# A change to a kernel

A Trainium2 kernel in raw Bass. Each change is traced through the code before it is run; then its result is given, and at the end why.

## The inputs

From the reference program:

~~~python
D_MODEL = 1024
BATCH = 1
SEQ = 256
DEPTH = 4
DEC_BATCH = 8
DEC_SEQ = 16
PAST_LEN = 128
CHUNK = 64
N_META = 16
N_MIXERS = 3
N_A = (DEPTH + N_MIXERS - 1) // N_MIXERS
N_B = (DEPTH + N_MIXERS - 2) // N_MIXERS
N_C = DEPTH // N_MIXERS
N_HEADS = 16
N_KV_HEADS = 4
HEAD_DIM = D_MODEL // N_HEADS
GROUP = N_HEADS // N_KV_HEADS
IDX_HEADS = 8
IDX_DIM = 64
TOP_K_MAX = 256
Q_BLOCK = 128
NEG_INF = -1e30
N_BUCKETS = 32
MAX_DISTANCE = 128
D_RNN = D_MODEL
LRU_BLOCKS = 4
LRU_BLOCK = D_RNN // LRU_BLOCKS
CONV_B = 4
LRU_C = 8.0
CONV_C = 3
D_FF = -(-8 * D_MODEL // (3 * 256)) * 256
RMS_EPS = 1e-6
kernel_name = "hybrid_dsa_rglru_shortconv_stream_step"
~~~

The reference program's inputs, by name, type and shape:

~~~text
x_prompt: float32 [1, 256, 1024]
x_sample: float32 [8, 16, 1024]
cache_k: float32 [2, 8, 128, 4, 64]
cache_v: float32 [2, 8, 128, 4, 64]
cache_kidx: float32 [2, 8, 128, 64]
state_h: float32 [1, 8, 1024]
state_conv_b: float32 [1, 8, 3, 1024]
state_conv_c: float32 [1, 8, 2, 1024]
meta_tokens: float32 [16, 1024]
rel_bias: float32 [32, 16]
norm_mix: float32 [4, 1024]
norm_ffn: float32 [4, 1024]
norm_final: float32 [1024]
a_wq: float32 [2, 1024, 1024]
a_wk: float32 [2, 1024, 256]
a_wv: float32 [2, 1024, 256]
a_wo: float32 [2, 1024, 1024]
a_wiq: float32 [2, 1024, 512]
a_wik: float32 [2, 1024, 64]
a_wiw: float32 [2, 1024, 8]
b_wy: float32 [1, 1024, 1024]
b_by: float32 [1, 1024]
b_wx: float32 [1, 1024, 1024]
b_bx: float32 [1, 1024]
b_conv_w: float32 [1, 4, 1024]
b_conv_b: float32 [1, 1024]
b_wr: float32 [1, 4, 256, 256]
b_br: float32 [1, 1024]
b_wi: float32 [1, 4, 256, 256]
b_bi: float32 [1, 1024]
b_lam: float32 [1, 1024]
b_wo: float32 [1, 1024, 1024]
b_bo: float32 [1, 1024]
c_win: float32 [1, 1024, 3072]
c_conv_w: float32 [1, 3, 1024]
c_wo: float32 [1, 1024, 1024]
f_wg: float32 [4, 1024, 2816]
f_wu: float32 [4, 1024, 2816]
f_wd: float32 [4, 2816, 1024]
~~~

## The kernel

This version passes the check below. Parts that the changes do not touch are left out, as marked.

~~~python
from contextlib import ExitStack
import numpy as np
import concourse.bass as bass
from concourse import mybir
F32 = mybir.dt.float32
F32R = mybir.dt.float32r
BF16 = mybir.dt.bfloat16
ALU = mybir.AluOpType
ACT = mybir.ActivationFunctionType
D = 1024
CH = D // 128
META, SEQ = 16, 256
NP_TOK = META + SEQ
NB, NQ, PAST = 8, 16, 128
T = NP_TOK + NB * NQ
# ... lines 16 to 18 left out
HEADS, KVH, HD = 16, 4, 64
# ... lines 20 to 22 left out
KEYS_S = PAST + NQ
KEYS_A = META + 2 * CHUNK
KEYS_B = NP_TOK
# ... lines 26 to 29 left out
REL = NP_TOK - 1
# ... lines 31 to 46 left out
    return k, sum(1 for kd, _ in REC[:k] if kd != "g")
# ... lines 48 to 53 left out
BUCKET_FROM = [0, 1, 2, 3, 4, 5, 6, 7, 8, 12, 16, 23, 32, 46, 64, 91]
def bucket_runs():
    ends = BUCKET_FROM[1:] + [REL + 1]
    runs = []
    for b, (lo, hi) in enumerate(zip(BUCKET_FROM, ends)):
        runs.append((REL - hi + 1, hi - lo, b))
        if b and lo < 128:
            runs.append((REL + lo, min(hi, 128) - lo, 16 + b))
    return runs
XC_P, XC_S = 3 + NP_TOK, 3 + NQ
XCW = XC_P + NB * XC_S
CC_P, CC_S = 2 + NP_TOK, 2 + NQ
# ... lines 66 to 68 left out
def core_groups(a):
    groups = []
    for gp in range(2):
        for t, r0 in ((0, 0), (0, 2), (1, 0), (1, 2)) if gp == 0 else ((0, 0), (1, 0), (0, 2), (1, 2)):
            groups.append([("prompt", gp, (t, gi, r)) for r in (r0, r0 + 1) for gi in range(2)])
        for half in range(2):
            groups.append([("sample", gp, 4 * half + b) for b in range(4)])
        if a == 0:
            groups.append([("meta", gp, 0)])
    return groups
GROUPS = [core_groups(a) for a in range(2)]
ITEMS = [[it for g in GROUPS[a] for it in g] for a in range(2)]
N_IT = [len(i) for i in ITEMS]
IB = [0, N_IT[0]]
# ... lines 83 to 88 stand in the diff
    at, k = [], 0
# ... lines 90 to 104 stand in the diff
def slot_of(a, n):
# ... lines 106 to 113 stand in the diff
        for its in GROUPS[a]:
            kind, of, what = its[0]
            if of != gp:
                continue
            if kind == "prompt":
                og.append((k + what[0], what[2] == 2))
                k += 2 if what[0] and what[2] else 0
            else:
                og.append((k, True))
                k += 1
    return og, k
OUT, N_OUT = zip(*[out_groups(a) for a in range(2)])
OB = [0, N_OUT[0]]
LAG_NORM, LAG_TURN, LAG_COPY, LAG_PV, LAG_HI, LAG_LO = 1, 3, 4, 5, 6, 7
WO_TAIL = 9
Q_LATE = 8
def dense_steps(a):
    half = N_IT[a] // 2
    steps = [[] for _ in range(N_IT[a] + LAG_PV + 1)]
    for b in range(32):
        steps[b * (half + Q_LATE) // 32].append((b // 8, b % 8))
    first, last = half + Q_LATE, N_IT[a] + LAG_PV - 1
# ... lines 136 to 142 left out
def program(nc, w_all, x_t, params, consts, rel_t, st_b, st_h, st_c, ck_t, cki_t, cv,
            y_t, k_t, v_t, ki_t, h_o, cb_o, cc_o):
    ctx = ExitStack()
    with ctx:
        cursor = [nc.sbuf_base if not callable(nc.sbuf_base) else nc.sbuf_base()]
        cursor[0] = (cursor[0] + 63) // 64 * 64
        def at(name, shape, dt, offset):
            return nc.alloc_sbuf_tensor_at(name, shape, dt, offset=offset)
# ... lines 151 to 153 left out
        def sb(name, shape, dt=F32):
            t = at(name, shape, dt, cursor[0])
            cursor[0] += size(shape, dt)
            return t
        class Region:
            def __init__(self, start, nbytes):
                self.at, self.end = start, start + nbytes
            def sb(self, name, shape, dt=F32):
                t = at(name, shape, dt, self.at)
                self.at += size(shape, dt)
                assert self.at <= self.end, (name, self.at - self.end)
                return t
        def sem(name):
            return ctx.enter_context(nc.semaphore(name))
        x = sb("x", [128, CH, T])
        ra = cursor[0]
        a_hi, a_lo = sb("a_hi", [128, CH, T], F32R), sb("a_lo", [128, CH, T], F32R)
        rb = cursor[0]
        b_hi, b_lo = sb("b_hi", [128, CH, T], F32R), sb("b_lo", [128, CH, T], F32R)
        buf_bytes = cursor[0] - rb
        raw = sb("raw", [128, RING, 1024])
# ... lines 175 to 181 stand in the diff
        cst = sb("cst", [128, NCONST])
        ones = sb("ones", [128, 128])
        ident_b = sb("ident_b", [128, 128], BF16)
        warm = sb("warm", [128, 16])
# ... lines 186 to 192 left out
        small = sb("small", [128, 12, CH])
        kiw = sb("kiw", [128, T])
        mask = [sb("mask_a", [128, KEYS_A], BF16), sb("mask_b", [128, KEYS_B], BF16),
                sb("mask_s", [128, KEYS_S + PAD_S], BF16)]
        fin = sb("fin", [128, 8])
        few = [sb(f"few{n}", [128, 128]) for n in range(2)]
        top8 = sb("top8", [128, 3, 8])
        w_tok = sb("w_tok", [128, 3, IH])
        rel_sb = sb("rel_sb", [16, 32])
        rel_row = sb("rel_row", [16, RELW])
        rh = cursor[0]
# ... lines 204 to 209 stand in the diff
        kz = R.sb("kz", [128, 2, 2, NP_TOK])
        k_s = R.sb("k_s", [128, NB, 2, KEYS_S])
        v_tok = R.sb("v_tok", [128, 5, 256])
        v_c = R.sb("v_c", [128, NB, 256])
        bias_p = R.sb("bias_p", [128, HEADS, NP_TOK])
        bias_s = R.sb("bias_s", [128, 2, KEYS_S])
        bias_m = R.sb("bias_m", [128, 2, META])
        rk = R.at
        ki_s = R.sb("ki_s", [128, NB, KEYS_S])
        few_t = [at(f"few_t{n}", [128, 512], F32, rk + 2048 * n) for n in range(2)]
        work = [R.sb("work_a", [128, KEYS_A]), R.sb("work_b", [128, KEYS_B]), R.sb("work_s", [128, KEYS_S + PAD_S])]
        R = Region(rb, buf_bytes)
        v_f = R.sb("v_f", [128, 2, T])
        qi_t = R.sb("qi_t", [128, 4, SEQ])
        qi_blk = R.sb("qi_blk", [128, NB, 128])
        kiz = R.sb("kiz", [128, 2, NP_TOK])
        NR = 4
        relu_p = [R.sb(f"relu_p{n}", [128, 2 * KEYS_A]) for n in range(NR)]
        relu_s = [R.sb(f"relu_s{n}", [128, KEYS_S]) for n in range(2)]
        w_blk = R.sb("w_blk", [128, NB, 128])
        w_exp = R.sb("w_exp", [128, 128])
        half_b, pt_bytes = CH * T * 2, 2 * 512 * 4
        assert pt_bytes <= half_b
        full_b = size([128, CH, T], F32)
        pt = [[at("pt00", [128, 2, 512], F32, rb + half_b), at("pt01", [128, 2, 512], F32, rb + full_b + half_b)],
              [at("pt10", [128, 2, 512], F32, ra), at("pt11", [128, 2, 512], F32, ra + pt_bytes)]]
        R = Region(rtemp, 4 * T * 4)
        NL = 5
        lg = [R.sb(f"lg{n}", [128, NP_TOK]) for n in range(NL)]
        nmx = R.sb("nmx", [128, 8])
        esum = R.sb("esum", [128, 8])
        rinv = R.sb("rinv", [128, 8])
        squared = [gate_s, up_s, silu_s, hid_s, sqsum, sq, std, rstd]
        yg = at("yg", [128, CH, T], F32, ra)
        R = Region(rh, hbytes)
# ... lines 245 to 249 left out
        ti = at("ti", [128, CH, T], F32, rb)
        th = at("th", [128, CH, T], F32, rb + size([128, CH, T], F32))
        cv1 = at("cv1", [128, 2, XCW], F32, rtemp)
        h_last = small[:, 0:9, :]
        R = Region(rh, hbytes)
# ... lines 255 to 258 left out
        assert cursor[0] <= nc.sbuf_usable_end, cursor[0]
        bank = [ctx.enter_context(nc.psum_tensor(f"bank{n}", [128, 512], F32)) for n in range(8)]
# ... lines 261 to 278 left out
        in_bias = sem("in_bias")
        zeroed, ZEROED = sem("zeroed"), 7 + NL
# ... lines 281 to 292 left out
        sc_done = sem("sc_done")
        relu_done = sem("relu_done")
        summed = sem("summed")
        wsum_done = sem("wsum_done")
# ... lines 297 to 307 stand in the diff
        gelu_ready, xb_ready = sem("gelu_ready"), sem("xb_ready")
        rows_set, tap_ready = sem("rows_set"), sem("tap_ready")
        xc_fed = sem("xc_fed")
        gate_out = sem("gate_out")
# ... lines 312 to 322 left out
        def width(item):
            kind, _, what = item
            return (KEYS_A, KEYS_B)[what[0]] if kind == "prompt" else KEYS_S if kind == "sample" else META
        def turned(item):
            kind, _, what = item
            if kind == "prompt":
                return [META, META + 128] if what[0] else [META]
            return [0]
        def dense_bank(a, k):
            return bank[(TILE0[LAYER_OF_A[a]] + 13 + k % 2) % 4]
# ... lines 333 to 343 stand in the diff
            return bank[4 + m] if m < 4 else bank[(t0 + 16 + m) % 4]
        def aff(i, k, c):
            return c if i is None else i * k + c
        C0 = [0, 0, 0, META]
        n = 0
        FED = []
        for l in range(DEPTH):
# ... lines 351 to 362 left out
            FED.append(f)
        FIRST0 = [0, 4, 8, 8]
        OUTS = [6, 6 + 2, 6 + 2 + 1, 6 + 2 + 1 + 6]
        def out_views(a, g, dst):
            kind, gp, what = GROUPS[a][g][0]
            ps = bank[6 + OUT[a][g][0] % 2]
            rows = [slice(0, 64), slice(64, 128)]
# ... lines 370 to 380 left out
        def backwards(v):
            n = v.shape[-1]
            return bass.AP(v.tensor, offset=v.offset + n - 1, ap=[list(v.ap[0]), [-1, n]])
        block = ctx.enter_context(nc.Block())
        @block.sync
        def _(sp):
# ... lines 387 to 398 left out
            for dst, src in ((cst, consts), (stb, st_b), (sth, st_h), (stc, st_c)):
                sp.dma_start(dst[:], src).then_inc(in_small, 16)
# ... lines 401 to 421 left out
            for m in (0, 4):
                sp.wait_ge(y_ready, m + 2)
                sp.dma_start(y_t[:, m:m + 2, :], yg[:, m:m + 2, META:T]).then_inc(y_out, 16)
            sp.wait_ge(y_out, 16 * 4)
        @block.gpsimd
        def _(pool):
            pool.memset(ones[:], 1.0).then_inc(pool_set, 1)
            pool.memset(eps_c[:], EPS).then_inc(pool_set, 1)
            def zeros_of_scores():
                for v in (w_blk, kiz, qi_blk):
                    pool.memset(v[:], 0.0).then_inc(zeroed, 1)
            def zeros_of_core():
                for v in (kz[:], q_blk[:]):
                    pool.memset(v, 0.0).then_inc(zeroed, 1)
            def zeros_of_rows(a):
                for v in lg:
                    pool.memset(v[:], 0.0).then_inc(zeroed, 1)
                pool.wait_ge(ss_done, 2 * LAYER_OF_A[a] + 1)
                pool.memset(v_p[:], 0.0).then_inc(zeroed, 1)
            def zeros_of_turned(a):
# ... lines 442 to 458 stand in the diff
                for pr in range(2):
                    pool.dma_start(bias_s[:, pr, :], bass.AP(scratch.tensor, offset=8 * pr * RELW + RELW - 1 - (REL - PAST) - (KEYS_S - 1),
                                   ap=[[RELW, 8], [1, NQ], [1, KEYS_S]])).then_inc(in_bias, 16)
                    pool.dma_start(bias_m[:, pr, :], bass.AP(scratch.tensor, offset=8 * pr * RELW + RELW - 1 - REL - (META - 1),
                                   ap=[[RELW, 8], [1, NQ], [1, META]])).then_inc(in_bias, 16)
                pool.dma_start(v_c[:], cv[a]).then_inc(in_bias, 16)
            def load_keys(a):
                pool.dma_start(ki_s[0:64, :, 0:PAST], cki_t[a]).then_inc(in_cache, 16)
                pool.dma_start(ki_s[64:128, :, 0:PAST], cki_t[a]).then_inc(in_cache, 16)
                for pr in range(2):
                    pool.dma_start(k_s[:, :, pr, 0:PAST], ck_t[a][:, pr]).then_inc(in_cache, 16)
            def squares(n, m, tile):
                if tile is not None:
# ... lines 472 to 475 left out
                else:
                    pool.wait_ge(acc_ready, acc_count(n, m))
                    pool.tensor_tensor(sq[:], x[:, m, :], x[:, m, :], ALU.mult).then_inc(sq_ready, 1)
                    pool.wait_ge(sq_ready, acc_count(n, m) - n + 1)
                    pool.tensor_tensor(sqsum[:], sqsum[:], sq[:], ALU.add).then_inc(acc_ready, 1)
# ... lines 481 to 486 stand in the diff
                pool.wait_ge(in_small, 64)
                pool.tensor_copy(xe[:, :, XC_P:XCW].rearrange("p c (b w) -> p c b w", b=NB)[:, :, :, 0:3], stb[:]).then_inc(rows_set, 1)
                pool.wait_ge(rows_set, 2)
                def tap(m):
# ... lines 491 to 494 left out
                    pool.tensor_scalar(cv1[:, m % 2, 0:n], xe[:, m, 0:n], par[:, P_CW, m:m + 1], par[:, P_CB, m:m + 1],
                                       ALU.mult, ALU.add).then_inc(tap_ready, 1)
# ... lines 497 to 536 left out
            for l in range(DEPTH):
                if l in LAYER_OF_A:
                    a = LAYER_OF_A.index(l)
# ... lines 540 to 549 left out
                    for gi in range(2):
                        rows = slice(64 * gi, 64 * gi + 64)
                        pool.dma_start(k_t[a][rows, :, 0:NP_TOK], kz[rows, gi, :, :]).then_inc(out_sem, 16)
                    for pr in range(2):
                        pool.dma_start(k_t[a][:, pr, NP_TOK:T].rearrange("p (b q) -> p b q", b=NB),
# ... lines 555 to 561 stand in the diff
                    pool.wait_ge(conv_ready, 3 * CH)
                    pool.tensor_copy(hist_c[:], histories(ce, CC_P, CC_S, 2, 1 + NB)).then_inc(hist, 1)
                    pool.wait_ge(hist, 3)
                    pool.dma_start(cc_o, hist_c[:]).then_inc(out_sem, 16)
# ... lines 566 to 572 left out
        def _(pe):
            def unit(i, u, k, blocks, rhs, c0, ps, first, last, fed_from=None, cols=128, done=True, half=None, after=None):
# ... lines 575 to 578 left out
                for n, (b, kc) in enumerate(blocks):
                    if fed_from is not None:
# ... lines 581 to 584 left out
                    mm = pe.matmul(out, wl, hi[:, kc, c0:T], start=False, stop=(last and n == len(blocks) - 1))
                    if done and n == len(blocks) - 1:
                        mm.then_inc(unit_used, 1)
                    elif half is not None and n == len(blocks) - 1:
                        mm.then_inc(half, 1)
# ... lines 590 to 624 left out
            def attention(l, a):
# ... lines 626 to 645 left out
                for n, c in enumerate((META, META + 128, S0)):
                    mm = pe.transpose(bank[5][:, 8 * n:8 * n + 8], kiw[64:72, c:c + 128], cst[64:72, C_ID + 64:C_ID + 72])
                mm.then_inc(aux_done, 1)
# ... lines 649 to 684 left out
                def values_by_token():
# ... lines 686 to 688 left out
                    for n in range(5):
                        for ch in range(2):
                            col = 256 * (n % 2) + 128 * ch
# ... lines 692 to 695 left out
                            mm = pe.transpose(bank[5 + n // 2][:, col:col + 128], src, ident)
                    mm.then_inc(vt_done, 1)
# ... lines 698 to 705 left out
                def dense(k, b):
# ... lines 707 to 713 left out
                    else:
                        j, kc, ends, (hi, lo) = 17 + 2 * (k - 4) + b // 4, b % 4, (0, 3), (b_hi, b_lo)
# ... lines 716 to 721 left out
                    pe.matmul(out, wh, hi[:, kc, c0:T], start=(kc == ends[0]), stop=False)
                    pe.matmul(out, wh, lo[:, kc, c0:T], start=False, stop=False)
                    mm = pe.matmul(out, wl, hi[:, kc, c0:T], start=False, stop=(kc == ends[1]))
                    if b == 7:
                        mm.then_inc(unit_used, 1)
                    elif k >= 4 and b == 3:
                        mm.then_inc(half_done, 1)
                def logits(n):
                    kind, gp, what = ITEMS[a][n]
                    keys = width(ITEMS[a][n])
                    if n < 2:
                        pe.wait_ge(evacuated, t0 + 12 + n)
                    else:
                        pe.wait_ge(lg_ready, IB[a] + n - 1)
# ... lines 736 to 745 stand in the diff
                        pe.wait_ge(evacuated, t0 + 9 + 4 * gp + 4)
                        pe.matmul(ps, sel_b[:, b, :], mask[2][:, 0:KEYS_S], start=True, stop=False)
                        mm = pe.matmul(ps, q_blk[:, gp, b, :], k_s[:, b, gp, :], start=False, stop=True)
                    else:
                        for gi in range(2):
# ... lines 751 to 781 stand in the diff
                    if kind == "prompt":
                        tiles = [0, 1, 2] if what[0] else [0, 2]
                        col = 128 * what[2]
                        for i in tiles:
                            for gi in range(2):
                                v = 64 * (2 * gp + gi)
                                src = p[:, i, 256 * gi:256 * gi + 256] if i < 2 else few_t[g % 2][:, 256 * gi:256 * gi + 256]
                                mm = pe.matmul(ps[64 * gi:64 * gi + 64, col:col + 256], v_tok[:, i, v:v + 64], src,
                                               start=(i == 0), stop=(i == 2))
                    elif kind == "sample":
                        pe.wait_ge(in_bias, 96 * (a + 1))
                        for n, (_, _, b) in enumerate(GROUPS[a][g]):
                            cols = slice(SLOT_COL[n], SLOT_COL[n] + 128)
                            v = slice(128 * gp, 128 * gp + 128)
                            if n == 0:
                                pe.matmul(ps[:], v_tok[:, 3 + b // 4, v], few_t[g % 2][:], start=True, stop=False)
                            mm = pe.matmul(ps[:, cols], v_c[:, b, v], p[:, 0, cols], start=False, stop=(n == 3))
                    else:
                        mm = pe.matmul(ps[:, 0:128], v_tok[0:META, 2, 128 * gp:128 * gp + 128], p[0:META, 0, 0:128],
                                       start=True, stop=True)
                    mm.then_inc(pv_done, 1)
# ... lines 803 to 813 left out
                pe.wait_ge(lg_ready, IB[a] + N_IT[a])
# ... lines 815 to 865 left out
            for c in range(3):
                for n, v in enumerate((sqsum, gate_s)):
                    mm = pe.matmul(bank[4][:, 8 * c:8 * c + 8], v[:, META + 128 * c:META + 128 * c + 128], ones[:, 0:8],
                                   start=(n == 0), stop=(n == 1))
            mm.then_inc(ss_done, 1)
# ... lines 871 to 873 left out
            pe.matmul(bank[5][:, 0:T - META], ones[:], up_s[:, 0:T - META], start=True, stop=True).then_inc(rows_out, 1)
        @block.scalar
        def _(act):
# ... lines 877 to 879 left out
            def split(i, k, u):
# ... lines 881 to 886 left out
                nc.scalar.activation(w_hi[:, s, :], raw[:, s, :], ACT.Copy).then_inc(hi_ready, 1)
            def normed(n, m, tile, dst, g):
                if tile is not None:
                    act.wait_ge(evacuated, tile + 1)
                nc.scalar.activation(dst[:, m, :], x[:, m, :], ACT.Copy, scale=par[:, g, m:m + 1]).then_inc(xhi, 1)
# ... lines 892 to 895 left out
            def rms(n):
# ... lines 897 to 899 left out
                nc.scalar.activation(std[:], bank[4][:, 0:T], ACT.Sqrt, bias=eps_c[:], scale=1.0 / D).then_inc(std_ready, 1)
            def residual(l, u_end, tile, dst, g):
                table(ACT.Sqrt)
                for m in range(CH):
# ... lines 904 to 907 left out
                    elif g == P_NFIN:
                        act.wait_ge(evacuated, tile + m + 1)
                        nc.scalar.activation(yg[:, m, :], x[:, m, :], ACT.Copy, scale=par[:, g, m:m + 1]).then_inc(gained, 1)
# ... lines 911 to 918 left out
            def ffn(l):
# ... lines 920 to 923 left out
                with act.Fori(0, FCH // 2) as i:
                    for j in range(2):
# ... lines 926 to 930 left out
                        dst = h_hi[:, bass.ds(i * 2 + j, 1), c0:T].rearrange("p o t -> p (o t)")
                        nc.scalar.activation(dst, hid_s[:, c0:T], ACT.Copy).then_inc(hid_hi, 1)
# ... lines 933 to 935 left out
            def attention(l, a):
# ... lines 937 to 941 left out
                def relu(r):
                    act.wait_ge(sc_done, 20 * a + r + 1)
                    src = bank[6 + r % 2]
                    if r < 12:
# ... lines 946 to 948 left out
                        keys = 2 * KEYS_A if r < 4 else KEYS_B
                        dst = relu_p[s % NR][:, 0:keys]
                    else:
# ... lines 952 to 954 left out
                        keys = KEYS_S
                        dst = relu_s[b % 2][:]
                    nc.scalar.activation(dst, src[:, 0:keys], ACT.Relu).then_inc(relu_done, 1)
# ... lines 958 to 961 left out
                for j in (9, 10, 11, 12):
                    split(None, 0, u0 + j + AHEAD)
                    if j == 10 and a == 0:
                        act.wait_ge(set_up, 1)
                        nc.scalar.activation(small[:, 2, :], small[:, 1, :], ACT.Exp, scale=-1.0).then_inc(set_up, 1)
                def exp(n):
                    keys = width(ITEMS[a][n])
                    act.wait_ge(lg_ready, IB[a] + n + 1)
                    b8 = n % 8
# ... lines 971 to 1004 stand in the diff
                        act.wait_ge(out_sem, 16 * OUTS[l])
                    for src, dst in out_views(a, g, b_hi):
                        ins = nc.scalar.activation(dst, src, ACT.Copy)
                    ins.then_inc(o_hi, 1)
                start = [step_of(a, k, 0) for k in range(8)]
                for n in range(N_IT[a] + LAG_HI):
                    if 0 <= n - LAG_COPY < N_IT[a] and USE[a][n - LAG_COPY][2]:
                        copies(n - LAG_COPY)
                    for g, e in enumerate(LAST[a]):
                        if e + LAG_HI == n and OUT[a][g][1]:
                            high(g)
                    if n < N_IT[a]:
# ... lines 1017 to 1021 left out
            def recurrent(l):
                u0, t0 = UNIT0[l], TILE0[l]
                c4, nc4 = par2[:, 2, :], par2[:, 3, :]
                def gelu(m):
                    act.wait_ge(evacuated, t0 + rec_unit("y", m)[1] + 1)
                    nc.scalar.activation(y_b[:, m, :], y_b[:, m, :], ACT.Gelu_apprx_tanh, bias=par[:, P_BY, m:m + 1]).then_inc(gelu_ready, 1)
                def biased(m):
                    act.wait_ge(evacuated, t0 + rec_unit("x", m)[1] + 1)
                    for v in (xe[:, m, 3:XC_P], xe[:, m, XC_P:XCW].rearrange("p (b w) -> p b w", b=NB)[:, :, 3:XC_S]):
                        nc.scalar.activation(v, v, ACT.Identity, bias=par[:, P_BX, m:m + 1]).then_inc(xb_ready, 1)
                def high(m):
                    act.wait_ge(conv_ready, m + 1)
                    nc.scalar.activation(b_hi[:, m, :], xc[:, m, :], ACT.Copy).then_inc(conv_hi, 1)
# ... lines 1035 to 1055 left out
                def merged_high(m):
                    act.wait_ge(yh_ready, m + 1)
                    nc.scalar.activation(b_hi[:, m, :], y_b[:, m, :], ACT.Copy).then_inc(hy_hi, 1)
# ... lines 1059 to 1075 left out
            def conv(l):
                u0, t0 = UNIT0[l], TILE0[l]
                rms(2 * l)
                for m in range(CH):
# ... lines 1080 to 1082 left out
                    nc.scalar.activation(b_hi[:, m, :], hid_s[:], ACT.Copy).then_inc(conv_hi, 1)
# ... lines 1084 to 1105 left out
            nc.scalar.activation(fin[:, 0:3], bank[4][:, 0:24:8], ACT.Sqrt, bias=eps_c[:], scale=1.0 / D).then_inc(std_ready, 1)
# ... lines 1107 to 1110 left out
        def _(dve):
# ... lines 1112 to 1184 left out
            def attention(l, a):
                u0, t0 = UNIT0[l], TILE0[l]
                c0 = C0[l]
                rows = [slice(0, 64), slice(64, 128)]
# ... lines 1189 to 1198 left out
                def indexer_q(j):
# ... lines 1200 to 1203 left out
                    for par_, p in enumerate(rows):
                        c = 64 * par_ + NQ * j
                        ins = nc.vector.tensor_tensor(qi_blk[p, :, c:c + NQ], streams(ps[p, S0:T]), streams(rstd[p, S0:T]), ALU.mult)
# ... lines 1207 to 1210 left out
                for par_, p in enumerate(rows):
                    ins = nc.vector.tensor_copy(kiz[p, par_, :], bank[4][p, 0:NP_TOK])
                ins.then_inc(aux_ready, 1)
                for par_ in range(2):
                    ins = nc.vector.tensor_tensor(
# ... lines 1216 to 1225 left out
                diag = bass.AP(w_blk[:].tensor, offset=w_blk[:].offset, ap=[list(w_blk[:].ap[0]), [128 + NQ, NB], [1, NQ]])
# ... lines 1227 to 1232 left out
                def sums(r):
# ... lines 1234 to 1236 left out
                    keys = (KEYS_A, KEYS_B)[t]
                    w = work[t][:, 0:keys]
                    for n, h in enumerate(heads):
                        src = relu_p[s % NR][:, keys * n:keys * n + keys]
                        if h == 0:
                            ins = nc.vector.tensor_scalar(w, src, w_tok[:, t, 0:1], None, ALU.mult)
                        else:
                            ins = nc.vector.scalar_tensor_tensor(out=w, in0=src, scalar=w_tok[:, t, h:h + 1], in1=w,
# ... lines 1245 to 1247 left out
                    ins.then_inc(summed, 1)
# ... lines 1249 to 1255 left out
                def mask_made(t):
                    nc.vector.tensor_scalar(mask[t][:], work[t][:], TAKEN, MASKED, ALU.not_equal, ALU.mult).then_inc(masks, 1)
                def keys_out(k):
                    ps = done(5 + k)
                    if k == 0:
                        dve.wait_ge(zeroed, ZEROED * a + 4)
# ... lines 1262 to 1270 left out
                def queries_out(m, ps):
                    if m == 0:
                        dve.wait_ge(zeroed, ZEROED * a + 5)
                    gp, r = m // 4, m % 4
                    queries(q_t[:, m, :], ps[:, META - c0:S0 - c0], rstd[:, META:S0])
                    for gi, p in enumerate(rows):
# ... lines 1277 to 1279 left out
                        ins = queries(q_blk[p, gp, 0:NB, c:c + NQ], streams(ps[p, S0 - c0:T - c0]), streams(rstd[p, S0:T]))
                    ins.then_inc(evacuated, 1)
                def values_out():
                    dve.wait_ge(vt_done, a + 1)
                    nc.vector.tensor_copy(v_tok[:, 0:2, :].rearrange("p t c -> p (t c)"), bank[5][:])
                    nc.vector.tensor_copy(v_tok[:, 2:4, :].rearrange("p t c -> p (t c)"), bank[6][:])
                    nc.vector.tensor_copy(v_tok[:, 4, :], bank[7][:, 0:256]).then_inc(vt_ready, 1)
                def spread():
                    dve.wait_ge(zeroed, ZEROED * a + 6 + NL)
                    dve.wait_ge(evacuated, t0 + 9)
                    nc.vector.tensor_copy(v_p[:, :, 4:12, 0:NQ], v_f[:, :, S0:T].rearrange("p c (b q) -> p c b q", b=NB)).then_inc(v_spread, 1)
                    nc.vector.tensor_copy(v_p[:, :, 0:4, 0:META], v_f[:, :, 0:META].rearrange("p c (o q) -> p c o q", o=1)
                                          .to_broadcast([128, 2, 4, META])).then_inc(v_spread, 1)
# ... lines 1293 to 1321 left out
                for _ in range(2):
# ... lines 1323 to 1330 left out
                for _ in range(2):
# ... lines 1332 to 1334 left out
                dve.wait_ge(in_bias, 96 * (a + 1))
                dve.wait_ge(zeroed, ZEROED * a + 6 + NL)
                def reduced(n):
                    kind, gp, what = ITEMS[a][n]
                    keys = width(ITEMS[a][n])
# ... lines 1340 to 1364 stand in the diff
                        ins = nc.vector.tensor_tensor(dst, src, hi.bitcast(F32), ALU.subtract)
                    ins.then_inc(o_ready, 1)
                def half_out(m):
                    if m % 2:
                        dve.wait_ge(unit_used, u0 + 17 + m // 2 + 1)
                    else:
                        dve.wait_ge(half_done, 4 * a + m // 2 + 1)
                    xm = x[:, m, c0:T]
                    nc.vector.tensor_tensor(xm, dense_bank(a, 4 + m)[:, 0:T - c0], xm, ALU.add).then_inc(evacuated, 1)
# ... lines 1374 to 1385 stand in the diff
                                dve.wait_ge(unit_used, u0 + 13 + k + 1)
                                queries_out(4 + k, dense_bank(a, k))
# ... lines 1388 to 1394 stand in the diff
                            split(None, 0, u0 + 13 + k + AHEAD)
                    if n == 2:
                        take(1)
                    if n == 3:
# ... lines 1399 to 1405 left out
            def recurrent(l):
                u0, t0 = UNIT0[l], TILE0[l]
                rows = lambda v: v.rearrange("p (b w) -> p b w", b=NB)
                def copy_out(k, kind, m):
                    if kind == "g":
                        return
                    dve.wait_ge(unit_used, u0 + k + 1)
                    ps = bank[(t0 + rec_unit(kind, m)[1]) % 4]
                    if kind == "y":
# ... lines 1415 to 1419 left out
                def taps(m):
# ... lines 1421 to 1429 left out
                    nc.vector.scalar_tensor_tensor(out=rows(xc[:, m, S0:T]), in0=rows(xe[:, m, XC_P:XCW])[:, :, 3:XC_S], scalar=cw(3),
                                                   in1=rows(cv[:, XC_P:XCW])[:, :, 0:NQ], op0=ALU.mult, op1=ALU.add).then_inc(conv_ready, 1)
                def rest(m):
                    dve.wait_ge(th_ready, m + 1)
                    dve.wait_ge(decays, 2 * m + 1)
                    nc.vector.scalar_tensor_tensor(out=qq[:, m, :], in0=qq[:, m, :], scalar=1.0, in1=th[:, m, :],
                                                   op0=ALU.add, op1=ALU.mult).then_inc(q_ready, 1)
                def recur(m0):
                    pair = (m0, m0 + 1)
                    first = lambda m: rows(xc[:, m, S0:T])[:, :, 0]
                    for m in pair:
                        dve.wait_ge(xs_ready, m + 1)
                        nc.vector.scalar_tensor_tensor(out=xc[:, m, :], in0=ti[:, m, :], scalar=1.0, in1=xc[:, m, :],
                                                       op0=ALU.add, op1=ALU.mult).then_inc(tail, 1)
                    for n, m in enumerate(pair):
                        dve.wait_ge(h0_ready, 2 * m + 2)
                        dve.wait_ge(tail, 3 * m0 + 1 + n)
                        nc.vector.tensor_tensor(first(m), first(m), h0a[:, m, :], ALU.add).then_inc(tail, 1)
                    for n, m in enumerate(pair):
                        dve.wait_ge(tail, 3 * m0 + 3 + n)
                        nc.vector.tensor_tensor_scan(qq[:, m, :], a_r[:, m, :], xc[:, m, :], 0.0, ALU.mult, ALU.add).then_inc(tail, 1)
# ... lines 1451 to 1453 left out
                def low(m):
                    dve.wait_ge(conv_hi, m + 1)
                    nc.vector.tensor_tensor(b_lo[:, m, :], xc[:, m, :], b_hi[:, m, :].bitcast(F32), ALU.subtract).then_inc(xc_fed, 1)
# ... lines 1457 to 1471 left out
            def conv(l):
# ... lines 1473 to 1475 left out
                rows = lambda v: v.rearrange("p (b w) -> p b w", b=NB)
                for m in range(CH):
                    nc.vector.tensor_copy(rows(ce[:, m, CC_P:CCW])[:, :, 0:2], stc[:, m, :, :])
                for m in range(CH):
                    def taken(j, dst):
                        split(None, 0, u0 + 3 * m + j + AHEAD)
                        dve.wait_ge(unit_used, u0 + 3 * m + j + 1)
                        scaled(dst[:], bank[(t0 + 3 * m + j) % 4]).then_inc(evacuated, 1)
# ... lines 1484 to 1607 left out
def kernel(**inputs):
# ... lines 1609 to 1622 left out
    ins = {
# ... lines 1624 to 1635 left out
    ins = {k: np.ascontiguousarray(v) for k, v in ins.items()}
# ... lines 1637 to 1658 left out
~~~

## The check

Each version is built for the chip and then run in the instruction-level simulator with its race detector on. The run must end, and the outputs must be finite and agree with the reference within bounds. A version can fail by a data race, a semaphore race, a deadlock, NaN or inf, wrong values, a read of memory that it has not written, or a refusal by the build. The simulator fills memory that was never written with NaN and refuses most reads of bytes that still belong to an earlier tile. The race detector takes semaphore waits and drains, with what follows from them, as order. Queue order serves between TensorE's matmuls and transposes, except in the row-tile case below; on another engine it does not order a compute instruction's write after an earlier compute instruction's read, whatever the distance. It also counts as data races, when nothing orders them, two engines on one PSUM bank and 32-partition quadrant, reads included; two matmuls from different row tiles of one tiling mode into one bank and quadrant; and two Pool instructions in which different Q7 cores both read or both write the same 16 partitions, the cores being counted from each operand's start partition. A wait on an engine's compute instruction covers its earlier compute instructions. Most reads of SBUF or PSUM bytes last written under another tensor's name are refused, padding included.

## Change 1, to the kernel above

~~~diff
--- before.py
+++ after.py
@@ -83,6 +83,8 @@
 GROUP_OF = [[g for g, its in enumerate(GROUPS[a]) for _ in its] for a in range(2)]
 LAST = [[max(n for n, h in enumerate(GROUP_OF[a]) if h == g) for g in range(len(GROUPS[a]))] for a in range(2)]
 GB = [0, len(GROUPS[0])]
+PROMPT = [[n for n, it in enumerate(ITEMS[a]) if it[0] == "prompt"] for a in range(2)]
+PB = [0, len(PROMPT[0])]
 def buffer_of(a, g):
     return (g - len(GROUPS[a]) // 2 * GROUPS[a][g][0][1]) % 2
 def turn_uses(a):
@@ -90,15 +92,12 @@
     for its in GROUPS[a]:
         kind, _, what = its[0]
         for s in range(len(its)):
-            if kind == "meta":
-                at.append((k, 0, True, None))
+            if kind == "meta" or (kind == "prompt" and what[0]):
+                at.append((k, 0, True))
                 k += 1
-            elif kind == "prompt" and what[0]:
-                at.append((k, 256 * (s % 2), s % 2 == 1, k + 1 if s == 3 else None))
-                k += (0, 1, 0, 2)[s]
             else:
-                at.append((k, 128 * s, s == 3, k + 1 if s == 3 else None))
-                k += (0, 0, 0, 2)[s]
+                at.append((k, s % 2, s % 2 == 1))
+                k += s % 2
     return at, k
 USE, N_USE = zip(*[turn_uses(a) for a in range(2)])
 UB = [0, N_USE[0]]
@@ -106,8 +105,6 @@
     g = GROUP_OF[a][n]
     return n - (LAST[a][g] - len(GROUPS[a][g]) + 1)
 SLOT_COL = (0, 256, 128, 384)
-def fourth(a, k):
-    return [g for g, its in enumerate(GROUPS[a]) if len(its) == 4][k]
 def out_groups(a):
     og, k = [], 0
     for gp in range(2):
@@ -175,7 +172,8 @@
         w_hi, w_lo = sb("w_hi", [128, RING, 1024], F32R), sb("w_lo", [128, RING, 1024], F32R)
         rtemp = cursor[0]
         gate_s, up_s, silu_s, hid_s = (sb(n, [128, T]) for n in ("gate_s", "up_s", "silu_s", "hid_s"))
-        v_p = at("v_p", [128, 2, 12, 32], F32, cursor[0])
+        rsq = cursor[0]
+        v_p = at("v_p", [128, 2, 12, 32], F32, rsq)
         sq, sqsum, std, rstd = (sb(n, [128, T]) for n in ("sq", "sqsum", "std", "rstd"))
         par = sb("par", [128, NPAR, CH])
         par2 = sb("par2", [128, 5, CH])
@@ -204,6 +202,8 @@
         h_hi, h_lo = sb("h_hi", [128, FCH, T], F32R), sb("h_lo", [128, FCH, T], F32R)
         hbytes = cursor[0] - rh
         ident = cst[:, C_ID:C_ID + 128]
+        bm = [at("bm0", [128, NP_TOK], F32, rsq), at("bm1", [128, NP_TOK], F32, rsq + 1088), sb("bm2", [128, NP_TOK])]
+        diag = [at(f"diag{n}", [128, 128], F32, rsq + 2176 + 512 * n) for n in range(4)]
         R = Region(rh, hbytes)
         q_t = R.sb("q_t", [128, CH, SEQ])
         q_blk = R.sb("q_blk", [128, 2, NB + 1, 128])
@@ -297,11 +297,12 @@
         masks = sem("masks")
         vt_done, vt_ready = sem("vt_done"), sem("vt_ready")
         lg_done, lg_ready = sem("lg_done"), sem("lg_ready")
-        ex_done, pn_ready = sem("ex_done"), sem("pn_ready")
+        ex_done, diag_ready = sem("ex_done"), sem("diag_ready")
+        rinv_ready, biased_ready = sem("rinv_ready"), sem("biased_ready")
         tr_done = sem("tr_done")
         pt_copied = sem("pt_copied")
         pv_done = sem("pv_done")
-        rinv_ready, few_ready = sem("rinv_ready"), sem("few_ready")
+        few_ready, few_turned, few_copied = sem("few_ready"), sem("few_turned"), sem("few_copied")
         v_spread = sem("v_spread")
         o_hi, o_ready = sem("o_hi"), sem("o_ready")
         conv_ready, conv_hi = sem("conv_ready"), sem("conv_hi")
@@ -333,11 +334,16 @@
         def logit_bank(a, n):
             return bank[(TILE0[LAYER_OF_A[a]] + 15 + n % 2) % 4]
         GROUPS4 = [sum(len(its) == 4 for its in GROUPS[a]) for a in range(2)]
-        FB = [0, 4 * GROUPS4[0]]
+        FB = [0, GROUPS4[0]]
+        def turned_bank(k):
+            n, c = ((4, 0), (5, 0), (4, 256))[k % 3]
+            return bank[n][:, c:c + 256]
+        def few_bank(f):
+            return bank[5][:, 256 + 128 * (f % 2):384 + 128 * (f % 2)]
         def fours(a, g):
             return sum(len(its) == 4 for its in GROUPS[a][:g])
         def uses_upto(a, g):
-            return UB[a] + USE[a][LAST[a][g]][0] + (2 if len(GROUPS[a][g]) == 4 else 1)
+            return UB[a] + USE[a][LAST[a][g]][0] + 1
         def acc_count(n, m):
             return CH * (n - 1) + m
         def out_bank(t0, m):
@@ -442,17 +448,6 @@
                 pool.wait_ge(wsum_done, NB * (a + 1))
                 pool.memset(few_t[0][:], 0.0)
                 pool.memset(few_t[1][:], 0.0).then_inc(zeroed, 1)
-            def few_keys(a):
-                for n, (kind, gp, _) in enumerate(ITEMS[a]):
-                    g, s = GROUP_OF[a][n], slot_of(a, n)
-                    if kind == "meta":
-                        continue
-                    pool.wait_ge(rinv_ready, IB[a] + n + 1)
-                    if fours(a, g) >= 2:
-                        pool.wait_ge(tr_done, uses_upto(a, fourth(a, fours(a, g) - 2)))
-                    c, b8 = (0 if kind == "prompt" else PAST), n % 8
-                    pool.tensor_scalar(few[fours(a, g) % 2][:, 32 * s:32 * s + 16], lg[n % NL][:, c:c + 16], rinv[:, b8:b8 + 1], None,
-                                       ALU.mult).then_inc(few_ready, 1)
             def load_core(a):
                 pool.dma_start(bias_p[:], bass.AP(scratch.tensor, offset=RELW - 1 - (REL - META - 128) - (NP_TOK - 1),
                                                   ap=[[1, 128], [RELW, HEADS], [1, NP_TOK]])).then_inc(in_bias, 16)
@@ -481,6 +476,26 @@
             def histories(rows, first, step_, width, n):
                 v = rows[:, :, first - width:first]
                 return bass.AP(v.tensor, offset=v.offset, ap=[list(v.ap[0]), list(v.ap[1]), [step_, n], [1, width]])
+            def rows_of_core(a):
+                pool.wait_ge(in_bias, 96 * (a + 1))
+                pool.wait_ge(vt_done, a + 1)
+                def biased(j):
+                    _, gp, (t, gi, r) = ITEMS[a][PROMPT[a][j]]
+                    keys = width(ITEMS[a][PROMPT[a][j]])
+                    pool.wait_ge(masks, 3 * a + 1 + t)
+                    if j >= 3:
+                        pool.wait_ge(lg_ready, IB[a] + PROMPT[a][j - 3] + 1)
+                    pool.tensor_tensor(bm[j % 3][:, 0:keys], backwards(bias_p[:, 4 * (2 * gp + gi) + r, 0:keys]), mask[t][:, 0:keys],
+                                       ALU.add).then_inc(biased_ready, 1)
+                j = 0
+                for n in range(N_IT[a]):
+                    while j < len(PROMPT[a]) and PROMPT[a][j] <= n + 2:
+                        biased(j)
+                        j += 1
+                    pool.wait_ge(rinv_ready, IB[a] + n + 1)
+                    if n >= 4:
+                        pool.wait_ge(tr_done, UB[a] + USE[a][n - 4][0] + 1)
+                    pool.tensor_scalar(diag[n % 4][:], ident, rinv[:, n % 8:n % 8 + 1], None, ALU.mult).then_inc(diag_ready, 1)
             def recurrent(l):
                 pool.wait_ge(unit_used, UNIT0[l])
                 pool.memset(xe[:, :, 0:3], 0.0).then_inc(rows_set, 1)
@@ -555,7 +570,7 @@
                                        k_s[:, :, pr, PAST:KEYS_S]).then_inc(out_sem, 16)
                     pool.dma_start(v_t[a], v_f[:]).then_inc(out_sem, 16)
                     zeros_of_turned(a)
-                    few_keys(a)
+                    rows_of_core(a)
                 if l == 1:
                     recurrent(l)
                 if l == 2:
@@ -736,10 +751,8 @@
                     ps = logit_bank(a, n)[:, 0:keys]
                     if kind == "prompt":
                         t, gi, r = what
-                        pe.wait_ge(masks, 3 * a + 1 + t)
                         pe.wait_ge(evacuated, t0 + 9 + 4 * gp + r + 1)
-                        pe.matmul(ps, ident_b[:], mask[t][:, 0:keys], start=True, stop=False)
-                        mm = pe.matmul(ps, q_t[:, 4 * gp + r, 128 * t:128 * t + 128], kz[:, gi, gp, 0:keys], start=False, stop=True)
+                        mm = pe.matmul(ps, q_t[:, 4 * gp + r, 128 * t:128 * t + 128], kz[:, gi, gp, 0:keys], start=True, stop=True)
                     elif kind == "sample":
                         b = what
                         pe.wait_ge(masks, 3 * a + 3)
@@ -751,31 +764,34 @@
                             mm = pe.matmul(ps, q_blk[:, gp, NB, :], kz[:, gi, gp, 0:META], start=(gi == 0), stop=(gi == 1))
                     mm.then_inc(lg_done, 1)
                 def turn(n):
-                    k, col, ends, small = USE[a][n]
+                    k, h, ends = USE[a][n]
                     g, s = GROUP_OF[a][n], slot_of(a, n)
-                    if col == 0:
-                        if k >= 2:
-                            pe.wait_ge(pt_copied, UB[a] + k - 1)
+                    if h == 0:
+                        if k >= 3:
+                            pe.wait_ge(pt_copied, UB[a] + k - 2)
                         else:
                             pe.wait_ge(scores_copied, a + 1)
                             pe.wait_ge(vt_ready, a + 1)
-                    pe.wait_ge(pn_ready, IB[a] + n + 1)
+                    pe.wait_ge(diag_ready, IB[a] + n + 1)
+                    ps = turned_bank(k)
                     for i, c in enumerate(turned(ITEMS[a][n])):
-                        mm = pe.transpose(bank[4 + k % 2][:, col + 128 * i:col + 128 * i + 128], lg[n % NL][:, c:c + 128], ident)
+                        mm = pe.matmul(ps[:, 128 * (h + i):128 * (h + i) + 128], lg[n % NL][:, c:c + 128], diag[n % 4][:],
+                                       start=True, stop=True)
                     if ends:
                         mm.then_inc(tr_done, 1)
-                    if small is not None:
-                        if small >= 2:
-                            pe.wait_ge(pt_copied, UB[a] + small - 1)
-                        else:
-                            pe.wait_ge(vt_ready, a + 1)
-                        pe.wait_ge(few_ready, FB[a] + 4 * fours(a, g) + 4)
-                        pe.transpose(bank[4 + small % 2][:, 0:128], few[fours(a, g) % 2][:], ident).then_inc(tr_done, 1)
+                    if s == 3:
+                        f = fours(a, g)
+                        if f >= 2:
+                            pe.wait_ge(few_copied, FB[a] + f - 1)
+                        pe.wait_ge(few_ready, 4 * FB[a] + 4 * f + 4)
+                        pe.transpose(few_bank(f), few[f % 2][:], ident).then_inc(few_turned, 1)
                 def values(g):
                     kind, gp, what = GROUPS[a][g][0]
                     p = pt[gp][buffer_of(a, g)]
                     og, ends = OUT[a][g]
                     pe.wait_ge(pt_copied, uses_upto(a, g))
+                    if len(GROUPS[a][g]) == 4:
+                        pe.wait_ge(few_copied, FB[a] + fours(a, g) + 1)
                     if og >= 2:
                         pe.wait_ge(o_ready, OB[a] + og - 1)
                     ps = bank[6 + og % 2]
@@ -971,34 +987,27 @@
                     nc.scalar.activation(lg[n % NL][:, 0:keys], lg[n % NL][:, 0:keys], ACT.Exp, bias=nmx[:, b8:b8 + 1],
                                          scale=-1.0, accum_out=esum[:, b8:b8 + 1]).then_inc(ex_done, 1)
                 def copies(n):
-                    k, col, _, small = USE[a][n]
+                    k = USE[a][n][0]
                     kind, gp, what = ITEMS[a][n]
-                    g = GROUP_OF[a][n]
-                    p, ps = pt[gp][buffer_of(a, g)], bank[4 + k % 2]
+                    g, s = GROUP_OF[a][n], slot_of(a, n)
+                    p, ps = pt[gp][buffer_of(a, g)], turned_bank(k)
                     act.wait_ge(tr_done, UB[a] + k + 1)
                     if g >= 2:
                         act.wait_ge(pv_done, GB[a] + g - 1)
-                    act.wait_ge(zeroed, ZEROED * (a + 1))
                     if kind == "prompt":
                         t, gi, r = what
                         view = p[:].rearrange("p i (g r q) -> p g r i q", g=2, r=2)
                         if t:
-                            nc.scalar.activation(view[:, :, r % 2, 0:2, :], ps[:].rearrange("p (g i q) -> p g i q", g=2, i=2),
+                            nc.scalar.activation(view[:, gi, r % 2, :, :], ps.rearrange("p (i q) -> p i q", i=2),
                                                  ACT.Copy).then_inc(pt_copied, 1)
                         else:
-                            nc.scalar.activation(view[:, :, :, 0, :], ps[:].rearrange("p (r g q) -> p g r q", g=2, r=2),
+                            nc.scalar.activation(view[:, :, r % 2, 0, :], ps.rearrange("p (g q) -> p g q", g=2),
                                                  ACT.Copy).then_inc(pt_copied, 1)
                     elif kind == "sample":
-                        nc.scalar.activation(p[:, 0, :].rearrange("p (b1 b2 q) -> p b2 b1 q", b1=2, b2=2),
-                                             ps[:].rearrange("p (b2 b1 q) -> p b2 b1 q", b1=2, b2=2), ACT.Copy).then_inc(pt_copied, 1)
+                        nc.scalar.activation(p[:, 0, :].rearrange("p (b1 b2 q) -> p b2 b1 q", b1=2, b2=2)[:, s // 2],
+                                             ps.rearrange("p (b1 q) -> p b1 q", b1=2), ACT.Copy).then_inc(pt_copied, 1)
                     else:
                         nc.scalar.activation(p[0:META, 0, 0:128], ps[0:META, 0:128], ACT.Copy).then_inc(pt_copied, 1)
-                    if small is not None:
-                        act.wait_ge(tr_done, UB[a] + small + 1)
-                        for s in range(4):
-                            rows = slice(32 * s, 32 * s + 32)
-                            ins = nc.scalar.activation(few_t[g % 2][rows, SLOT_COL[s]:SLOT_COL[s] + 128], bank[4 + small % 2][rows, 0:128], ACT.Copy)
-                        ins.then_inc(pt_copied, 1)
                 def high(g):
                     act.wait_ge(pv_done, GB[a] + g + 1)
                     if g < 2:
@@ -1340,25 +1349,41 @@
                     dve.wait_ge(lg_done, IB[a] + n + 1)
                     if n >= NL:
                         dve.wait_ge(tr_done, UB[a] + USE[a][n - NL][0] + 1)
-                        dve.wait_ge(few_ready, FB[a] + sum(it[0] != "meta" for it in ITEMS[a][:n - NL + 1]))
                     if kind == "prompt":
                         t, gi, r = what
-                        bias = bias_p[:, 4 * (2 * gp + gi) + r, 0:keys]
+                        j = PROMPT[a].index(n)
+                        dve.wait_ge(biased_ready, PB[a] + j + 1)
+                        bias = bm[j % 3][:, 0:keys]
                     elif kind == "sample":
-                        bias = bias_s[:, gp, :]
+                        bias = backwards(bias_s[:, gp, :])
                     else:
-                        bias = bias_m[:, gp, :]
-                    nc.vector.tensor_tensor_reduce(lg[n % NL][:, 0:keys], logit_bank(a, n)[:, 0:keys], backwards(bias), -1.0, 3.0e38,
+                        bias = backwards(bias_m[:, gp, :])
+                    nc.vector.tensor_tensor_reduce(lg[n % NL][:, 0:keys], logit_bank(a, n)[:, 0:keys], bias, -1.0, 3.0e38,
                                                    ALU.add, ALU.min, nmx[:, n % 8:n % 8 + 1]).then_inc(lg_ready, 1)
-                def normalise(n):
-                    keys = width(ITEMS[a][n])
+                def inverse(n):
                     dve.wait_ge(ex_done, IB[a] + n + 1)
-                    b8 = n % 8
-                    nc.vector.reciprocal(rinv[:, b8:b8 + 1], esum[:, b8:b8 + 1]).then_inc(rinv_ready, 1)
+                    nc.vector.reciprocal(rinv[:, n % 8:n % 8 + 1], esum[:, n % 8:n % 8 + 1]).then_inc(rinv_ready, 1)
+                def few_keys(n):
+                    kind, gp, _ = ITEMS[a][n]
+                    if kind == "meta":
+                        return
+                    f, s = fours(a, GROUP_OF[a][n]), slot_of(a, n)
+                    if f >= 2:
+                        dve.wait_ge(few_turned, FB[a] + f - 1)
                     dve.wait_ge(rinv_ready, IB[a] + n + 1)
-                    many = {"prompt": slice(META, keys), "sample": slice(0, PAST), "meta": slice(0, META)}[ITEMS[a][n][0]]
-                    nc.vector.tensor_scalar(lg[n % NL][:, many], lg[n % NL][:, many], rinv[:, b8:b8 + 1], None,
-                                            ALU.mult).then_inc(pn_ready, 1)
+                    c = 0 if kind == "prompt" else PAST
+                    nc.vector.tensor_scalar(few[f % 2][:, 32 * s:32 * s + 16], lg[n % NL][:, c:c + 16], rinv[:, n % 8:n % 8 + 1], None,
+                                            ALU.mult).then_inc(few_ready, 1)
+                def few_out(g):
+                    f = fours(a, g)
+                    dve.wait_ge(few_turned, FB[a] + f + 1)
+                    if g >= 2:
+                        dve.wait_ge(pv_done, GB[a] + g - 1)
+                    dve.wait_ge(zeroed, ZEROED * (a + 1))
+                    for s in range(4):
+                        p = slice(32 * s, 32 * s + 32)
+                        ins = nc.vector.tensor_copy(few_t[g % 2][p, SLOT_COL[s]:SLOT_COL[s] + 128], few_bank(f)[p, :])
+                    ins.then_inc(few_copied, 1)
                 def low(g):
                     dve.wait_ge(o_hi, OB[a] + OUT[a][g][0] + 1)
                     for (src, dst), (_, hi) in zip(out_views(a, g, b_lo), out_views(a, g, b_hi)):
@@ -1374,12 +1399,19 @@
                 start = [step_of(a, k, 0) for k in range(8)]
                 ends = [step_of(a, k, 7) for k in range(4)] + [step_of(a, 4 + m // 2, 4 * (m % 2) + 3) for m in range(8)]
                 for n in range(N_IT[a] + LAG_LO):
+                    for g, e in enumerate(LAST[a]):
+                        if e + LAG_COPY == n and len(GROUPS[a][g]) == 4:
+                            few_out(g)
                     if n < N_IT[a]:
                         reduced(n)
+                    if 0 <= n - 2 < N_IT[a]:
+                        few_keys(n - 2)
                     if n == 0:
                         split(None, 0, u0 + 12 + AHEAD)
                     if 0 <= n - LAG_NORM < N_IT[a]:
-                        normalise(n - LAG_NORM)
+                        inverse(n - LAG_NORM)
+                    if n == N_IT[a] + LAG_LO - 1:
+                        low(len(LAST[a]) - 1)
                     for k in range(12):
                         if ends[k] + 1 == n:
                             if k < 4:
@@ -1388,7 +1420,7 @@
                             else:
                                 half_out(k - 4)
                     for g, e in enumerate(LAST[a]):
-                        if e + LAG_LO == n and OUT[a][g][1]:
+                        if e + LAG_LO == n < N_IT[a] + LAG_LO - 1 and OUT[a][g][1]:
                             low(g)
                     for k in range(8):
                         if start[k] + 1 == n:
~~~

### Trace

1. Hunks in order.
- `PROMPT`, `PB`: indices of prompt items.
- `turn_uses`: a use `k` now holds one t=1 or meta item, or two other items; `fourth` goes.
- `rsq`; `bm0`, `bm1`, `diag0..3` are laid over `v_p`/`sq`/`sqsum`; `bm2` is new.
- Semaphores: `pn_ready` out; `diag_ready`, `biased_ready`, `few_turned`, `few_copied` in.
- `turned_bank(k)`: bank 4 low, bank 5 low, bank 4 high; `few_bank`: bank 5 columns 256 to 511.
- Pool: `few_keys` out, `rows_of_core` in (writes `bm`, `diag`).
- TensorE: `logits` loses the mask matmul; `turn` multiplies by `diag`; `values` waits `few_copied`.
- ScalarE `copies`: reads `turned_bank(k)`, loses the `few_t` copies.
- VectorE: `reduced` reads `bm`; `inverse`, `few_keys`, `few_out`; last `low` moved.

2. Item tables, a=0. For gp 0, groups 0 and 1 (t=0) are items 0 to 7, groups 2 and 3 (t=1) items 8 to 15, samples 16 to 23, meta 24. Uses: items 0,1 give k=0; 2,3 k=1; 4,5 k=2; 6,7 k=3; items 8 to 15 give k=4 to 11; samples k=12 to 15; meta k=16. `tr_done` rises once per use, so use k is signalled by value k+1, which `act.wait_ge(tr_done, UB[a] + k + 1)` expects. `pt_copied` also rises once per use.

3. PSUM placement by use. `((4, 0), (5, 0), (4, 256))[k % 3]` gives: k=0 bank 4 [0:256], k=1 bank 5 [0:256], k=2 bank 4 [256:512], k=3 bank 4 [0:256], k=4 bank 5 [0:256], k=5 bank 4 [256:512], k=6 bank 4 [0:256]. Two of three slots share bank 4, all on 128 partitions. The Trainium skill, PSUM — Partial Sum Buffer, states that two engines on one bank and quadrant collide even at disjoint columns, and the check counts this as a data race.

4. Is the write of use k ordered after the copy of the last use in its bank? The guard is `pe.wait_ge(pt_copied, UB[a] + k - 2)` for k >= 3, which covers copies 0 to k-3: the same columns, not the same bank.
- k=2, item 4: the branch `k >= 3` is false, so TensorE waits only `scores_copied`, `vt_ready`, `diag_ready >= 5`, and writes bank 4 while copy k=0 reads bank 4.
- k=3, item 6: waits `pt_copied >= 1`. Its slot neighbour k=2 is not yet signalled by an earlier turn's copy; copy k=2 reads bank 4 [256:512] after `tr_done >= 3` (item 5). Turn 6 writes bank 4 [0:128] next.
- k=6, item 10: waits `pt_copied >= 4` (copy k=3); copy k=5 reads bank 4.

5. Does another chain order copy k=2 before turn(6)? Turn(6) waits `diag_ready >= 7`. `diag[2]` waits `rinv_ready >= 7` and `tr_done >= USE[2]+1 = 2`. `inverse(6)` waits `ex_done >= 7`. On ScalarE step n issues `copies(n - LAG_COPY)` first and then work under `if n < N_IT[a]:`; the call of `exp` is in left-out lines 1017 to 1021. Copy k=2 is `copies(5)`, step 9. If `exp(6)` stood after step 9, `ex_done` would cover it, but `LAG_TURN` = 3 and `LAG_NORM` = 1 place `inverse(6)` at VectorE step 7. That bound can be tested from printed lines: `copies(5)` needs `tr_done >= 3`, and VectorE step 7 precedes `few_keys(7)` at step 9, so nothing printed ties `exp(6)` behind `copies(5)`; with `exp(n)` at step n, `exp(6)` covers only copies issued up to step 6, i.e. `copies(1)` at step 5 (k=0). That closes k=3 against copy 0 but not against copy 2. For k=2: `exp(4)` at step 4 precedes `copies(1)` at step 5, so copy 0 is not covered either. No printed TensorE wait before turn(6) names `pt_copied >= 3`: `values(0)` waits `uses_upto` = 2. Bank 4 is thus written by TensorE and read by ScalarE with no order.

6. Bank 5 and `few_bank`. Item 3 has s=3: `pe.transpose(few_bank(0), ...)` writes bank 5 [256:384] directly after the matmul carrying `tr_done` = 2. Copy k=1 (`copies(3)`) waits exactly `tr_done >= 2` and reads bank 5 [0:256]. The transpose waits `few_ready >= 4` only (f=0). `few_keys(3)` at VectorE step 5 waits `rinv_ready >= 4`, which descends from `ex_done >= 4`; `copies(3)` cannot precede `exp(3)`, since it depends on turn(3), which depends on `exp(3)` through `diag`. In the other direction `copies(3)` waits no `few_turned`. This pair is unordered whatever the left-out lines hold. Further, `few_out(0)` on VectorE reads bank 5 after `few_turned >= 1` with no wait on `pt_copied`: VectorE read against ScalarE read on one bank, also counted as a race.

7. SBUF aliases. `bm0` spans rsq+0 to 1088 (272×4), `bm1` 1088 to 2176, `diag0..3` 2176 to 4224. `sq` is 1600 bytes, `sqsum` 1600, `std` begins at 3200; `diag2` (3200 to 3712) and `diag3` (3712 to 4224) lie in `std`, ending before `rstd` at 4800, which `queries_out` still reads. `v_p` spans 3072 bytes; `pool.wait_ge(vt_done, a + 1)` orders the overwrites after the value transposes. Pool writes `bm[j % 3][:, 0:keys]` and the whole `diag` before their readers, by `biased_ready` and `diag_ready`. Whether `sq`, `sqsum`, `std` are rewritten before the next read sits in left-out lines.

8. Ring reuse. `bm[j % 3]` waits `lg_ready >= PROMPT[j-3]+1`, covering the earlier reader. `diag[n % 4]` waits the use of item n-4: n=4 needs `tr_done >= 1`, turn(1), which needs only `diag` 0 and 1; no cycle. `rinv` column n%8 is rewritten at `inverse(n+8)`, after `reduced(n+8)` waited `tr_done` of item n+3, whose turn waited `diag_ready`, so Pool's read is covered. `lg` reuse lost its `few_ready` wait: `few_keys(n-2)` reads `lg` on VectorE, `reduced(n+3)` rewrites it and waits `tr_done` of item n-2 only. For item 0, `reduced(5)` waits `tr_done >= 1`, which holds no `few_ready`; same-engine order does not count for a write after a read. `reduced(5)` also waits `lg_done >= 6`; whether a `few_ready` wait precedes `logits(5)` on TensorE depends on left-out lines, so this is a possible further race.

9. Legality and values. Pool's new operands are all SBUF, starting at partition 0. The `turn` matmul gives `lg.T @ diag`, the transpose scaled by `rinv`, output 128 columns in one bank; `start=True` clears bits, not data, and nothing accumulates there. `few_out` has one PSUM input. The SBUF growth is 1088 bytes; the total cannot be formed. Deadlock: `few_out(0)` at step 7 needs `few_turned`, which needs `few_keys(3)` from step 5; that runs forward. `few_out` inherits the `zeroed` wait dropped from `copies`.

10. Weighing. Certain on every schedule, since the detector goes by waits: the bank 5 conflict of step 6, TensorE transpose against ScalarE copy k=1, then VectorE `few_out` against the same copy. The bank 4 conflicts of steps 4 and 5 follow close behind and rest partly on the position of `exp`. The `lg` write after read is possible only. No build refusal or earlier deadlock shows in the printed lines. The run should stop in the first attention layer with a PSUM bank conflict, a data race.

Verdict before the run: it fails with a data race (chance of passing: 3 in 100).

### Result

The version failed with a data race.

~~~text
PsumBankConflict: PSUM bank conflict (core 0): Activation READ(bank5) and the earlier PE WRITE(bank5) both use PSUM bank 5, partitions 0-31, and nothing orders them: the earlier instruction is PE instruction #413 and engine Activation is only synchronized with PE instructions through #412.
Prior Instruction I-1918 :  PE Matmult wait:S[few_ready]>=4 out=[dt.float32@bank5_set+256:[[512, 128], [1, 128]]] in=[dt.float32@cst_68_set:[[280, 128], [1, 128]], dt.float32@few0_86_set:[[128, 128], [1, 128]]] start_tensor_calc=True stop_tensor_calc=True is_transpose=True tile_size=(128, 128) tile_position=(0, 0)  update:S[few_turned]++1
Current Instruction I-7541 : ACT Activation wait:S[tr_done]>=2 out=[dt.float32@pt00_128_set+128:[[1024, 128], [256, 2], [1, 128]]] in=[dt.float32@bank5_set:[[512, 128], [1, 256]], 0, 1, 0] func=ActivationFunctionType.Copy  update:S[pt_copied]++1
~~~

## Trying a fix

Step 6 found this: #413 is its `few_bank(0)` transpose (`few_ready`>=4, bank5+256), and the Activation read is copy k=1, synchronized only through #412 by `tr_done`>=2. The repair keeps `few` alone in bank 5, turned blocks in bank 4 (steps 4 and 5), each awaiting the latest copy.

~~~diff
--- before.py
+++ after.py
@@ -337,6 +337,5 @@
         FB = [0, GROUPS4[0]]
         def turned_bank(k):
-            n, c = ((4, 0), (5, 0), (4, 256))[k % 3]
-            return bank[n][:, c:c + 256]
+            return bank[4][:, 256 * (k % 2):256 * (k % 2) + 256]
         def few_bank(f):
             return bank[5][:, 256 + 128 * (f % 2):384 + 128 * (f % 2)]
@@ -768,6 +767,6 @@
                     g, s = GROUP_OF[a][n], slot_of(a, n)
                     if h == 0:
-                        if k >= 3:
-                            pe.wait_ge(pt_copied, UB[a] + k - 2)
+                        if k >= 1:
+                            pe.wait_ge(pt_copied, UB[a] + k)
                         else:
                             pe.wait_ge(scores_copied, a + 1)
@@ -782,6 +781,6 @@
                     if s == 3:
                         f = fours(a, g)
-                        if f >= 2:
-                            pe.wait_ge(few_copied, FB[a] + f - 1)
+                        if f >= 1:
+                            pe.wait_ge(few_copied, FB[a] + f)
                         pe.wait_ge(few_ready, 4 * FB[a] + 4 * f + 4)
                         pe.transpose(few_bank(f), few[f % 2][:], ident).then_inc(few_turned, 1)
~~~

Use k enters bank 4 only after all copies through k-1, and transpose f enters bank 5 only after `few_out` f-1, so each bank alternates one writer and one reader. The new risk is a deadlock: `turn(n)` needs `copies(n-1)`, which ScalarE issues at step n+3 before its `exp`, so the wait runs forward if left-out lines follow the lags. The `lg` reuse of step 8 is closed by `lg_ready` inside `logits`. A hidden fault over the aliases stays possible. Chance of passing: 77 in 100.

The patched version passed the check.

The run confirms that each conflict of steps 4 to 6 is gone and that no second fault shows; it was not run on a chip. The patch cures the fault. It gives up the overlap of turning one use while ScalarE copies the previous one. The three parts of the patch, one placement and two waits, were not tested singly. Uses alternating over both banks, with a use number for the small transpose and its copy on ScalarE as in the original kernel, should also serve; this was not run. In "ScalarE issues at step n+3 before its `exp`", the step follows from the printed loop and `LAG_COPY`; the place of `exp` is a guess at left-out lines.

## Why change 1 failed

The rule, from the check's terms and the Trainium skill, PSUM — Partial Sum Buffer: two engines must not use one bank and quadrant unordered, even at disjoint columns. In the original kernel the small transpose had its own use number and so its own turn in `bank[4 + small % 2]`, incremented `tr_done`, and waited `pt_copied` (for the first two uses `vt_ready`). A chip would be harmed whenever the two overlap: the skill page reports `PSUM_COLLISION` and wrong data for the reader.

The trace in hindsight. Step 6 decided it and named the reported pair. Its "whatever the left-out lines hold", like "Certain on every schedule" in step 10, says too much: had TensorE issued `turn(3)` before `logits(6)`, a chain through `lg_done`, `lg_ready` and an `exp(6)` ahead of `copies(3)` would have ordered the pair. The message shows that nothing does. Step 8 is false in "this is a possible further race": `reduced(5)` waits `tr_done >= 1`, turn(1) waits `diag_ready >= 2`, hence `inverse(1)`, which VectorE issues at step 2 after `few_keys(0)`; a wait on an engine's compute instruction covers its earlier compute instructions. For every item from 5 on, the wait `pe.wait_ge(lg_ready, IB[a] + n - 1)` in `logits(n)` serves too: it names `reduced(n - 2)`, which VectorE issues after `few_keys(n - 5)`. The patched version keeps those lines. Step 5 rested on the left-out call of `exp`, step 7 on left-out rewrites of `sq`, `sqsum`, `std`. Step 1 leaves `std` out of its list of overlaid tensors; step 7 rightly puts `diag2` and `diag3` there. The bank 4 conflicts and VectorE's read of bank 5 against the copy were never reported, since the first run stopped before them; the patched version has neither. The patched version's pass shows that the build accepts the change as patched and that no deadlock or wrong value lay behind the race.

To carry over. When a change packs several PSUM slots into column ranges of one bank, check every wait per bank and quadrant, not per columns, and check that each TensorE write into that bank is ordered before the read, through an increment that the reader waits on, or after it, through a wait that the read has ended; otherwise give the write another bank.
